# HGRN2 mixer schedule tightened to an 18-step period, with a stretched last head pair, moved routing slots, a shorter vector-row list and half-width factor products

A Trainium2 kernel in raw Bass, reviewed for correctness before it was run.

## The reference

~~~python
import math
import jax, jax.numpy as jnp
from jax import lax
import numpy as np
D_MODEL = 1024
BATCH = 1
SEQ = 256
DEPTH = 2
CHUNK = 64
N_MIXERS = 2
NORM_EPS = 1e-6
ATTN_HEADS = 16
ATTN_KV_HEADS = 4
ATTN_HEAD_DIM = 64
ATTN_GROUP = ATTN_HEADS // ATTN_KV_HEADS
ATTN_WINDOW = 128
WINDOW_CHUNKS = ATTN_WINDOW // CHUNK
ROPE_THETA = 10000.0
ATTN_IN_DIM = (ATTN_HEADS + 2 * ATTN_KV_HEADS) * ATTN_HEAD_DIM
HGRN_HEADS = 8
HGRN_KEY_DIM = D_MODEL // HGRN_HEADS
HGRN_VAL_DIM = D_MODEL // HGRN_HEADS
HGRN_IN_DIM = 4 * D_MODEL
PEER_HEADS = 8
PEER_N_KEYS = 128
PEER_N_EXPERTS = PEER_N_KEYS * PEER_N_KEYS
PEER_TOPK = 16
PEER_QUERY_DIM = 256
PEER_HALF = PEER_QUERY_DIM // 2
PEER_BLOCK = 128
N_ATTN_LAYERS = (DEPTH + N_MIXERS - 1) // N_MIXERS
N_HGRN_LAYERS = DEPTH // N_MIXERS
kernel_name = "hybrid_swa_hgrn2_peer_trunk"
def rmsnorm(x, gain):
    xf = x.astype(jnp.float32)
    y = xf * lax.rsqrt(jnp.mean(xf * xf, axis=-1, keepdims=True) + NORM_EPS)
    return (y * gain.astype(jnp.float32)).astype(x.dtype)
def rope_tables(seq):
    pos = jnp.arange(seq, dtype=jnp.float32)
    inv_freq = ROPE_THETA ** (-jnp.arange(0, ATTN_HEAD_DIM, 2, dtype=jnp.float32) / ATTN_HEAD_DIM)
    ang = pos[:, None] * inv_freq[None, :]
    return jnp.cos(ang)[None, :, None, :], jnp.sin(ang)[None, :, None, :]
def apply_rope(t, cos, sin):
    t1, t2 = jnp.split(t, 2, axis=-1)
    return jnp.concatenate([t1 * cos - t2 * sin, t2 * cos + t1 * sin], axis=-1)
def swa_attention(xn, w_in, sinks, w_out):
    B, S, _ = xn.shape
    nC = S // CHUNK
    qkv = xn @ w_in
    q, k, v = jnp.split(qkv, [ATTN_HEADS * ATTN_HEAD_DIM, (ATTN_HEADS + ATTN_KV_HEADS) * ATTN_HEAD_DIM], axis=-1)
    cos, sin = rope_tables(S)
    q = apply_rope(q.reshape(B, S, ATTN_HEADS, ATTN_HEAD_DIM).astype(jnp.float32), cos, sin)
    k = apply_rope(k.reshape(B, S, ATTN_KV_HEADS, ATTN_HEAD_DIM).astype(jnp.float32), cos, sin)
    v = v.reshape(B, S, ATTN_KV_HEADS, ATTN_HEAD_DIM).astype(jnp.float32)
    qc = q.reshape(B, nC, CHUNK, ATTN_KV_HEADS, ATTN_GROUP, ATTN_HEAD_DIM)
    kc = k.reshape(B, nC, CHUNK, ATTN_KV_HEADS, ATTN_HEAD_DIM)
    vc = v.reshape(B, nC, CHUNK, ATTN_KV_HEADS, ATTN_HEAD_DIM)
    def shift(t, j):
        return jnp.pad(t, ((0, 0), (j, 0), (0, 0), (0, 0), (0, 0)))[:, :nC]
    offsets = list(range(WINDOW_CHUNKS - 1, -1, -1))
    k_band = jnp.concatenate([shift(kc, j) for j in offsets], axis=2)
    v_band = jnp.concatenate([shift(vc, j) for j in offsets], axis=2)
    chunk_idx = jnp.arange(nC)[:, None]
    valid = jnp.concatenate([jnp.broadcast_to(chunk_idx >= j, (nC, CHUNK)) for j in offsets], axis=1)
    scores = jnp.einsum('bcqkgd,bcskd->bckgqs', qc, k_band) * (ATTN_HEAD_DIM ** -0.5)
    scores = jnp.where(valid[None, :, None, None, None, :], scores, -jnp.inf)
    sink = sinks.astype(jnp.float32).reshape(1, 1, ATTN_KV_HEADS, ATTN_GROUP, 1, 1)
    m = jnp.maximum(jnp.max(scores, axis=-1, keepdims=True), sink)
    p = jnp.exp(scores - m)
    probs = p / (jnp.sum(p, axis=-1, keepdims=True) + jnp.exp(sink - m))
    out = jnp.einsum('bckgqs,bcskd->bcqkgd', probs, v_band).reshape(B, S, ATTN_HEADS * ATTN_HEAD_DIM)
    return out.astype(xn.dtype) @ w_out
def hgrn2(xn, w_in, lower_bound, out_gain, w_out):
    B, S, _ = xn.shape
    nC = S // CHUNK
    q, f, i, g = jnp.split(xn @ w_in, 4, axis=-1)
    q = jax.nn.silu(q.astype(jnp.float32))
    gate = lower_bound + (1.0 - lower_bound) * jax.nn.sigmoid(f.astype(jnp.float32))
    log_f = jnp.log(gate)
    k = 1.0 - gate
    iv = i.astype(jnp.float32)
    def to_chunks(t, d):
        return t.reshape(B, nC, CHUNK, HGRN_HEADS, d).transpose(1, 0, 3, 2, 4)
    qs = to_chunks(q, HGRN_KEY_DIM)
    ks = to_chunks(k, HGRN_KEY_DIM)
    vs = to_chunks(iv, HGRN_VAL_DIM)
    bs = jnp.cumsum(to_chunks(log_f, HGRN_KEY_DIM), axis=-2)
    causal = jnp.tril(jnp.ones((CHUNK, CHUNK), dtype=bool))
    def step(state, inp):
        qc, kc, vc, bc = inp
        diff = bc[:, :, :, None, :] - bc[:, :, None, :, :]
        decay = jnp.exp(jnp.where(causal[:, :, None], diff, -jnp.inf))
        scores = jnp.einsum('bhtd,bhsd,bhtsd->bhts', qc, kc, decay)
        o = jnp.einsum('bhts,bhse->bhte', scores, vc) + jnp.einsum('bhtd,bhde->bhte', qc * jnp.exp(bc), state)
        b_last = bc[:, :, -1:, :]
        state = jnp.exp(b_last)[:, :, 0, :, None] * state + jnp.einsum('bhsd,bhse->bhde', kc * jnp.exp(b_last - bc), vc)
        return state, o
    state0 = jnp.zeros((B, HGRN_HEADS, HGRN_KEY_DIM, HGRN_VAL_DIM), jnp.float32)
    _, o = lax.scan(step, state0, (qs, ks, vs, bs))
    o = o.transpose(1, 0, 3, 2, 4).reshape(B, S, HGRN_HEADS, HGRN_VAL_DIM)
    o = rmsnorm(o, out_gain) * jax.nn.silu(g.astype(jnp.float32)).reshape(B, S, HGRN_HEADS, HGRN_VAL_DIM)
    return o.reshape(B, S, D_MODEL).astype(xn.dtype) @ w_out
def peer_ffn(xn, w_q, sub_keys, u_tab, v_tab):
    B, S, D = xn.shape
    xb_all = xn.reshape(-1, PEER_BLOCK, D)
    keys_f = sub_keys.astype(jnp.float32)
    def block(xb):
        q = (xb @ w_q).reshape(PEER_BLOCK, PEER_HEADS, 2, PEER_HALF).astype(jnp.float32)
        s = jnp.einsum('phcd,hckd->phck', q, keys_f)
        sv, si = lax.top_k(s, PEER_TOPK)
        cand = sv[:, :, 0, :, None] + sv[:, :, 1, None, :]
        cv, ci = lax.top_k(cand.reshape(PEER_BLOCK, PEER_HEADS, PEER_TOPK * PEER_TOPK), PEER_TOPK)
        i1 = jnp.take_along_axis(si[:, :, 0], ci // PEER_TOPK, axis=-1)
        i2 = jnp.take_along_axis(si[:, :, 1], ci % PEER_TOPK, axis=-1)
        expert = i1 * PEER_N_KEYS + i2
        gates = jax.nn.softmax(cv, axis=-1)
        u = u_tab[expert]
        act = jax.nn.gelu(jnp.einsum('pd,phkd->phk', xb, u).astype(jnp.float32), approximate=False)
        return jnp.einsum('phk,phkd->pd', (gates * act).astype(xb.dtype), v_tab[expert])
    return lax.map(block, xb_all).reshape(B, S, D)
def setup_inputs(seed: int = 0) -> dict:
    key = jax.random.key(seed)
    ks = jax.random.split(key, 16)
    f32 = jnp.float32
    nrm = lambda k, shape, scale: jax.random.normal(k, shape, f32) * scale
    return {
        'x': nrm(ks[0], (BATCH, SEQ, D_MODEL), 1.0),
        'mixer_norm': 1.0 + nrm(ks[1], (DEPTH, D_MODEL), 0.01),
        'attn_w_in': nrm(ks[2], (N_ATTN_LAYERS, D_MODEL, ATTN_IN_DIM), D_MODEL ** -0.5),
        'attn_sinks': nrm(ks[3], (N_ATTN_LAYERS, ATTN_HEADS), 0.5),
        'attn_w_out': nrm(ks[4], (N_ATTN_LAYERS, ATTN_HEADS * ATTN_HEAD_DIM, D_MODEL), (ATTN_HEADS * ATTN_HEAD_DIM) ** -0.5),
        'hgrn_w_in': nrm(ks[5], (N_HGRN_LAYERS, D_MODEL, HGRN_IN_DIM), D_MODEL ** -0.5),
        'hgrn_lb_raw': nrm(ks[6], (N_HGRN_LAYERS, HGRN_HEADS * HGRN_KEY_DIM), 0.5),
        'hgrn_out_norm': 1.0 + nrm(ks[7], (N_HGRN_LAYERS, HGRN_VAL_DIM), 0.01),
        'hgrn_w_out': nrm(ks[8], (N_HGRN_LAYERS, D_MODEL, D_MODEL), D_MODEL ** -0.5),
        'ffn_norm': 1.0 + nrm(ks[9], (DEPTH, D_MODEL), 0.01),
        'peer_w_q': nrm(ks[10], (DEPTH, D_MODEL, PEER_HEADS * PEER_QUERY_DIM), D_MODEL ** -0.5),
        'peer_sub_keys': nrm(ks[11], (DEPTH, PEER_HEADS, 2, PEER_N_KEYS, PEER_HALF), PEER_HALF ** -0.5),
        'peer_u': nrm(ks[12], (DEPTH, PEER_N_EXPERTS, D_MODEL), D_MODEL ** -0.5),
        'peer_v': nrm(ks[13], (DEPTH, PEER_N_EXPERTS, D_MODEL), D_MODEL ** -0.5),
        'final_norm': 1.0 + nrm(ks[14], (D_MODEL,), 0.01),
    }
def reference(x, mixer_norm, attn_w_in, attn_sinks, attn_w_out, hgrn_w_in, hgrn_lb_raw, hgrn_out_norm,
              hgrn_w_out, ffn_norm, peer_w_q, peer_sub_keys, peer_u, peer_v, final_norm):
    lb = jnp.cumsum(jax.nn.softmax(hgrn_lb_raw.astype(jnp.float32), axis=0), axis=0)
    lb = lb - lb[0]
    h = x
    for i in range(DEPTH):
        xn = rmsnorm(h, mixer_norm[i])
        j = i // N_MIXERS
        if i % N_MIXERS == 0:
            h = h + swa_attention(xn, attn_w_in[j], attn_sinks[j], attn_w_out[j])
        else:
            h = h + hgrn2(xn, hgrn_w_in[j], lb[j], hgrn_out_norm[j], hgrn_w_out[j])
        h = h + peer_ffn(rmsnorm(h, ffn_norm[i]), peer_w_q[i], peer_sub_keys[i], peer_u[i], peer_v[i])
    return rmsnorm(h, final_norm)
_drawn_inputs = setup_inputs
def setup_inputs(seed=0):
    import zlib
    import numpy as np
    out = dict(_drawn_inputs(seed))
    spreads = {}
    factors = {'mixer_norm': 6.552,
     'attn_sinks': 8.0,
     'hgrn_out_norm': 42.442,
     'ffn_norm': 25.16,
     'peer_sub_keys': 2.669,
     'peer_u': 2.932,
     'final_norm': 33.047}
    for name, (base, spread) in spreads.items():
        noise = np.random.default_rng([zlib.crc32(name.encode()), seed]).standard_normal(out[name].shape)
        drawn = base * np.exp(spread * noise) if base else spread * noise
        out[name] = __import__('jax').numpy.asarray(drawn.astype(out[name].dtype))
    for name, factor in factors.items():
        out[name] = (out[name] * factor).astype(out[name].dtype)
    return out
~~~

## The kernel before

This version passed the check below.

Parts that the change does not touch are left out, as marked.

~~~python
from contextlib import ExitStack
import numpy as np
import concourse.bass as bass
from concourse import mybir
F32 = mybir.dt.float32
U32 = mybir.dt.uint32
U8 = mybir.dt.uint8
ALU = mybir.AluOpType
ACT = mybir.ActivationFunctionType
AX = mybir.AxisListType.X
P = 128
TILES = 2
D = 1024
KT = D // P
EPS = 1e-6
HALF = 512
ITERS = 4
GQ, HD = 4, 64
QK = (GQ + 1) * HD
AW = (GQ + 2) * HD
AIN = KT * AW
CHUNK = 64
BLOCKED = -3e38
HH = 2
LEVELS = 7
PH, KEYS, TOPK = 8, 128, 16
EXPERTS = KEYS * KEYS
RH = 2
RHC = RH * 2
RING = 8
DIAGS = 4
PER = PH * TOPK
PHASES = 4
LOWEST = -3.4e38
HEAD = 8
ATTN_HEAD = 2
ATTN_PERIOD = 21
HGRN_PERIOD = 20
MIXED = 105
UNITS = 5
UNIT_HOMES = 3
CHUNKS = 6
FIRST_CHUNK = (0, 2, 3, 4, 5)
HEAD_EXP = (115, 124)
RESIDUAL = 32
class Pair:
    def __init__(self, pe, copy, score, dve, exp):
        self.pe, self.copy, self.score, self.dve, self.exp = pe, copy, score, dve, exp
def spread(*stretches):
    return tuple(q for a, b in stretches for q in range(a, b))
SECOND = (Pair(spread((4, 12)), 12, 13, spread((14, 20), (21, 26)), 22),
          Pair(spread((120, 128)), 0, 1, (3, 5) + spread((8, 12)) + (13, 15, 17, 19, 21), 14),
          Pair(spread((120, 128)), 0, 1, (3, 5) + tuple(range(8, 25, 2)), 17))
THIRD = (Pair(spread((20, 31)), 31, 32, spread((33, 39), (42, 45), (46, 48)), 43),
         Pair(spread((22, 28)), 28, 29, spread((32, 36)) + (37,) + spread((39, 43), (54, 56)), 44),
         Pair(spread((11, 26)), 26, 27, tuple(range(28, 49, 2)), 41))
FOURTH = (Pair(spread((50, 66)), 66, 67, (68,) + spread((70, 73), (75, 81)) + (88,), 85),
          Pair(spread((45, 57)), 57, 58, spread((59, 63)) + (74, 75, 77) + spread((79, 83)), 78),
          Pair(spread((36, 52)), 52, 53, tuple(range(54, 75, 2)), 67))
FIRST_HEAD_ONE = spread((3, 9)) + (10,)
HEAD_DVE = {0: tuple(range(111, 118)), 1: (118, 119, 120, 122, 123, 125, 126)}
class InOrder:
    def __init__(self, engine, done):
        self.engine, self.done, self.n = engine, done, 0
    def restart(self):
        self.engine.sem_clear(self.done)
        self.n = 0
    def __call__(self, instruction):
        self.n += 1
        instruction.then_inc(self.done, 1)
        self.engine.wait_ge(self.done, self.n)
def bands(ap, n):
    return ap.rearrange("p (n w) -> p n w", n=n)
def pair_plan(p, unit):
    return (SECOND, THIRD, FOURTH)[unit - 2][(p + 1) // 2]
HGRN_ROWS = (1, 5, 11, 13, 15, 17, 19, 21, 55, 56, 57, 75, 77, 93, 94, 96, 123, 126)
VECTOR_ROWS = ((1, 8, 11, 12, 27, 29, 38, 49, 53, 55, 57, 59, 63, 65, 66, 85, 123, 126), HGRN_ROWS, HGRN_ROWS,
               (1, 4, 6, 8, 10, 12, 14))
def vector_row(n):
    return n % PER in VECTOR_ROWS[n // PER]
def vector_rows(n):
    return sum(vector_row(m) for m in range(n))
def tensor_rows(n):
    return n - vector_rows(n)
def heads_at(tile, i):
    return i if tile == 0 else (3, 0, 1, 2)[i]
def hgrn_out_loads(n):
    return n + 1 if n < ITERS else n
def unit_part(x):
    n, s = x // 4, x % 4
    return ((1, 0), (1, 1), (0, 1), (0, 0))[s] if n == ITERS else (s // 2, s % 2)
def unit_load(x):
    return x if x < 16 else {16: 14, 17: 15, 18: 13}[x] if x < 19 else x - 3
def unit_home(load):
    return load % UNIT_HOMES if load < 16 else (load + 1) % UNIT_HOMES
def loads_into_home(load):
    return sum(unit_home(m) == unit_home(load) for m in range(load + 1))
def factors_before(tile, i):
    per = LEVELS + 1
    return i * per if tile == 0 else ITERS * per + i * (per + 1)
def scores_before(tile, i):
    return (tile * ITERS + i) * (LEVELS + 1)
def trunk(nc, x, cos, sin, masks_attn, masks_hgrn, ident_in, iota_in, gains, mixer_gain, sinks, lb_raw, out_gain,
          attn_in, attn_out, hgrn_in, hgrn_out, route_w, experts, out):
    with ExitStack() as ctx:
        def sb(name, shape, dtype=F32):
            return ctx.enter_context(nc.sbuf_tensor(name, shape, dtype))
        def ps(name, shape):
            return ctx.enter_context(nc.psum_tensor(name, shape, F32))
        def sem(name):
            return ctx.enter_context(nc.semaphore(name))
        ring = sb("ring", [P, RING * 2 * D])
        wmix = sb("wmix", [P, UNIT_HOMES + 1, 2 * D])
        wroute = sb("wroute", [P, ITERS, (KT + 1) * RHC * P])
        h = sb("h", [P, TILES, D])
# ... lines 116 to 178 left out
        part = cut(mix)
        hkq = part(4 * P)
        hk, hq = hkq[:, 0:2 * P], hkq[:, 2 * P:4 * P]
        sufpre = part(4 * P)
        suf, pre = sufpre[:, 0:2 * P], sufpre[:, 2 * P:4 * P]
        kq = bands(part(2 * 4 * P), 2)
        scT = part(2 * P)
# ... lines 186 to 266 left out
        h_proj, h_act, h_gs, h_odd = sem("h_proj"), sem("h_act"), sem("h_gs"), sem("h_odd")
        h_factors, h_score = sem("h_factors"), sem("h_score")
        h_decayed, h_decayedT_ps, h_decayedT = sem("h_decayed"), sem("h_decayedT_ps"), sem("h_decayedT")
        h_o, h_sq, h_ims, h_rstd = sem("h_o"), sem("h_sq"), sem("h_ims"), sem("h_rstd")
# ... lines 271 to 274 left out
        ROPE = ((cos_t, cos), (sin_t, sin))
        EARLY = ((amask, masks_attn), (sink_t[:], sinks.to_broadcast([P, 4 * GQ])))
        LATE = ((lbr[:], lb_raw), (iota16[:], iota_in.to_broadcast([P, TOPK])), (hmask[:], masks_hgrn),
# ... lines 278 to 320 left out
        def _(sp):
# ... lines 322 to 355 left out
            for to, of in ROPE:
                sp.dma_start(to, of).then_inc(rope_in, 16)
            half = AIN // 2
            sp.dma_start(win0(0)[:, 0:half], attn_in[0][:, 0:half]).then_inc(wattn0_in[0], 16)
# ... lines 360 to 372 left out
            for to, of in LATE:
                sp.dma_start(to, of).then_inc(late_in, 16)
            load_route(0, 1)
            load_route(0, 2)
# ... lines 377 to 401 left out
        def _(pool):
# ... lines 403 to 407 left out
            for n in range(PHASES * PER):
# ... lines 409 to 422 left out
                if late < 0:
                    pool.indirect_dma_start(
                        out=ring[:, k * 2 * D:(k + 1) * 2 * D], out_offset=None, in_=experts,
                        in_offset=bass.IndirectOffsetOnAxis(ap=idx[:, q:q + 1], axis=0),
                    ).then_inc(slot_in[k], 16)
                else:
                    pool.indirect_dma_start(
                        out=u_rows(k), out_offset=None, in_=half_experts,
                        in_offset=bass.IndirectOffsetOnAxis(ap=late_idx[:, 0, late:late + 1], axis=0),
                    ).then_inc(slot_in[k], 16)
            for j in range(2):
                pool.indirect_dma_start(
                    out=v_rows(slot_of(PHASES * PER - 2 + j)), out_offset=None, in_=half_experts,
                    in_offset=bass.IndirectOffsetOnAxis(ap=late_idx[:, 1, j:j + 1], axis=0),
                ).then_inc(late_v[j], 16)
        @block.scalar
        def _(act):
            link = InOrder(act, act_done)
            def copy(to, of, scale=1.0):
                return act.activation(to, of, ACT.Copy, scale=scale)
            def norm_squares(k, tile):
                act.activation(xn[:, tile], h[:, tile], ACT.Square, accum_out=ss[:]).then_inc(ss_ready, 1)
# ... lines 445 to 475 left out
            def attention(i, r):
# ... lines 477 to 488 left out
                elif r == 32:
                    act.wait_ge(a_oT_ps, n + 1)
                    copy(a_oT(n), bands(ab[:, 0, 256:512], 2)).then_inc(a_oT_ready, 1)
            def hgrn(tile, i, r):
                n = tile * ITERS + i
                if r == 14:
# ... lines 495 to 548 left out
            def beside(p, q):
                tile = 1 - own_tile(p)
                if q == 2 and p:
                    act.wait_ge(h_ready, evacuations(p))
                    norm_squares(norm_at(p, 0), tile)
                elif q == 3 and p:
                    norm_sqrt(norm_at(p, 0), rstd[:])
                elif q == 6 and p == 3:
                    act.wait_ge(norm_done, norm_at(3, 0) + 1)
                    copy(mix[:, D:2 * D], y[:]).then_inc(gain_kept, 1)
                elif p == 0 and q < 2:
                    stash_qkv(q + 2)
                elif p == 0 and q == 2:
                    route_copy(1, 2)
                elif p == 0 and q == FIRST_HEAD_ONE[3] + 2:
                    route_exp(1)
                elif q == 85 and p == 0:
                    act.wait_ge(lb_zero, 1)
                    act.activation(lbe[:], lbp[:], ACT.Exp).then_inc(lb_exp, 1)
                for unit in range(2, UNITS):
                    if q == pair_plan(p, unit).copy:
                        route_copy(p * UNITS + unit, 0)
                    elif q == pair_plan(p, unit).exp:
                        route_exp(p * UNITS + unit)
                if p == 3:
                    return
                for i in range(ITERS):
                    if p == 0:
                        attention(i, q - ATTN_HEAD - ATTN_PERIOD * i)
                    else:
                        hgrn(tile, i, q - HEAD - HGRN_PERIOD * i)
                if q == MIXED + 2:
                    act.wait_ge(h_ready, evacuations(p) + 1)
                    norm_squares(norm_at(p, 1), tile)
                elif q == MIXED + 5:
                    norm_sqrt(norm_at(p, 1), rroute[:, tile:tile + 1])
                u = (p + 1) * UNITS
                if q == MIXED + 4:
                    route_copy(u, 0)
                elif q == MIXED + 5:
                    route_copy(u, 1)
                elif q == MIXED + 9:
                    route_copy(u + 1, 2)
                for unit in range(2):
                    if q == HEAD_EXP[unit]:
                        route_exp(u + unit)
            act.dma_start(ident[:], ident_in).then_inc(ident_sem, 16)
            act.dma_start(gainT[:], mixer_gain).then_inc(gainT_in, 16)
            for to, of in EARLY:
                act.dma_start(to, of).then_inc(early_in, 16)
            warm_table(0)
            act.wait_ge(x0_in, 16)
            norm_squares(0, 0)
            norm_sqrt(0, rstd[:])
            v0(0)
            qk0(0)
            v0(1)
            exp0(0)
            qk0(1)
            v0(2)
            pT0(0)
# ... lines 610 to 649 left out
        def _(dve):
# ... lines 651 to 707 left out
                dve.wait_ge(a_score, g + 1)
                side = bands(sm[:, g % 2 * HALF:(g % 2 + 1) * HALF], GQ)
                for half in range(2):
                    last = dve.scalar_tensor_tensor(side[:, half:GQ:2], bands(banks0(g)[2 - half][:, 0:2 * P], 2), HD ** -0.5,
                                                    amask[:, 0:128].unsqueeze(1).broadcast_to([P, 2, P]), ALU.mult, ALU.add)
                link(last)
                shifts(g, g, side)
            def attention(i, r):
                n = ITERS + i
                w = 192
                if r == 8:
                    rotate(n, 1, stash[:, i])
                elif r == 9:
                    rotated(n)
                elif r == 17:
                    dve.wait_ge(a_score, n + 1)
                    for half, bank in ((0, ab[:, 1]), (1, cbank[:])):
                        last = dve.scalar_tensor_tensor(
                            prob[:, half:GQ:2, 2 * P - w:2 * P], bands(bank[:, 0:2 * w], 2),
                            HD ** -0.5, amask[:, 128:320].unsqueeze(1).broadcast_to([P, 2, w]), ALU.mult, ALU.add)
                    link(last)
                elif r == 18:
                    shifts(n, i, prob[:, :, 2 * P - w:2 * P])
                elif r == 22:
                    denominators(n)
                elif r == 25:
                    dve.wait_ge(a_pT_ps, ITERS + 2 * i + 2)
                    dve.tensor_copy(pT[:, HALF:D], cbank[:]).then_inc(a_pT_dve, 1)
                elif r == 29:
                    weigh(n, ab[:, 0])
            def produce(level):
                to = kq[:, level % 2]
                if level == 1:
                    dve.tensor_tensor(to[:, 2 * P:4 * P], hq, pre, ALU.mult).then_inc(h_factors, 1)
                else:
                    dve.tensor_tensor(to, hkq, sufpre, ALU.mult).then_inc(h_factors, 1)
            def extend(tile, i, level):
                dve.wait_ge(h_factors, factors_before(tile, i) + level + 1)
                b = 1 << (level - 1)
                blocks = 2 * P // (2 * b)
                pv = pre.rearrange("p (n two b) -> p n two b", two=2, b=b)
                sv_ = suf.rearrange("p (n two b) -> p n two b", two=2, b=b)
                link(dve.tensor_tensor(sv_[:, :, 0], sv_[:, :, 0], pv[:, :, 1, b - 1:b].broadcast_to([P, blocks, b]), ALU.mult))
                link(dve.tensor_tensor(pv[:, :, 1], pv[:, :, 1], pv[:, :, 0, b - 1:b].broadcast_to([P, blocks, b]), ALU.mult))
            def consume(tile, i, level):
                dve.wait_ge(h_score, scores_before(tile, i) + level + 1)
                side = (cbank[:], ab[:, 1])[level % 2][:, 0:256]
                if level == LEVELS:
                    return dve.tensor_copy(bands(scT, 2)[0:CHUNK, :, CHUNK:P], bands(side, 2)[0:CHUNK, :, CHUNK:P])
                return dve.copy_predicated(bands(scT, 2), hmask[:, level].unsqueeze(1).broadcast_to([P, 2, P]), bands(side, 2))
            def hgrn(tile, i, r):
                n = tile * ITERS + i
                if r == 15:
                    dve.wait_ge(h_act, n + 1)
                    dve.memset(suf, 1.0)
                    dve.tensor_scalar(hk, pre, -1.0, 1.0, ALU.mult, ALU.add)
                    dve.tensor_tensor(bands(hq, HH), ab[:, :, 0:P], sig_q(tile), ALU.mult).then_inc(h_factors, 1)
                    dve.wait_ge(h_factors, factors_before(tile, i) + 1)
                    produce(1)
                    extend(tile, i, 1)
                elif r == 16:
                    dve.tensor_tensor(gg(tile), ab[:, :, 3 * P:4 * P], gg(tile), ALU.mult).then_inc(h_gs, 1)
                elif 17 <= r <= 22:
                    level = r - 15
                    link(consume(tile, i, level - 2))
                    produce(level)
                    extend(tile, i, level)
                elif r == 23:
                    link(consume(tile, i, 6))
                    if tile == 0:
                        dve.tensor_tensor(k_decayed(tile), bands(hk, HH), bands(suf, HH), ALU.mult).then_inc(h_decayed, 1)
                    else:
                        dve.tensor_tensor(kq[:, 0, 2 * P:4 * P], hq, pre, ALU.mult).then_inc(h_factors, 1)
                elif r == 24:
                    consume(tile, i, 7).then_inc(h_odd, 1)
# ... lines 783 to 928 left out
            def beside(p, q):
# ... lines 930 to 932 left out
                    if vector_rows(p * PER):
                        dve.wait_ge(v_added, vector_rows(p * PER))
                    add_up(tile, acc[:])
                elif q == 3 and p:
                    norm_ims(norm_at(p, 0))
                elif q == 4 and p == 3:
                    norm_scale(norm_at(p, 0), tile, rstd[:], 5)
                elif q == 4 and p:
                    norm_plain(norm_at(p, 0), tile)
                elif q in (6, 7) and p in (1, 2):
                    gained(norm_at(p, 0), 0, 1, q - 6, ab[:, q - 6])
                if p == 0 and q in FIRST_HEAD_ONE:
                    route_head(1, FIRST_HEAD_ONE.index(q))
                if p == 0 and q == 84:
                    dve.tensor_tensor(lbp[:], lbr[:], lbr[:], ALU.subtract).then_inc(lb_zero, 1)
                elif p == 0 and q == 87:
                    dve.wait_ge(lb_exp, 1)
                    link(dve.reciprocal(lbp[:], lbe[:]))
                    link(dve.tensor_tensor(lbe[:], lbe[:], lbp[:], ALU.mult))
                    link(dve.tensor_tensor(lb[:], lbe[:], lbe[:], ALU.subtract))
                    dve.tensor_scalar(one_lb[:], lb[:], -1.0, 1.0, ALU.mult, ALU.add).then_inc(lb_ready, 1)
                for unit in range(2, UNITS):
                    if q in pair_plan(p, unit).dve:
                        route_pair(p * UNITS + unit, pair_plan(p, unit).dve.index(q))
                if p == 3:
                    return
                for i in range(ITERS):
                    if p == 0:
                        attention(i, q - ATTN_HEAD - ATTN_PERIOD * i)
                    else:
                        hgrn(tile, i, q - HEAD - HGRN_PERIOD * i)
                if q == MIXED:
                    if p == 0:
                        dve.wait_ge(a_outproj, 2 * ITERS)
                    else:
                        dve.wait_ge(h_outproj, p * ITERS)
                    add_up(tile, y[:])
                    if p == 0:
                        link(dve.memset(scT, 0.0))
                elif q == MIXED + 2:
                    gained(norm_at(p, 1), 1, 2 + (p + 1) // 2, 0, ab[:, 0])
                    gained(norm_at(p, 1), 1, 2 + (p + 1) // 2, 1, ab[:, 1])
                elif q == MIXED + 4:
                    norm_ims(norm_at(p, 1))
                elif q == MIXED + 5:
                    norm_scale(norm_at(p, 1), tile, rroute[:, tile:tile + 1], p + 2)
                for unit in range(2):
                    if q in HEAD_DVE[unit]:
                        route_head((p + 1) * UNITS + unit, HEAD_DVE[unit].index(q))
            norm_ims(0)
            norm_plain(0, 0)
            dve.wait_ge(gainT_in, 16)
            gained(0, 0, 0, 0, ab[:, 0])
            gained(0, 0, 0, 1, ab[:, 1])
            dve.wait_ge(rope_in, 16 * len(ROPE))
            rope0(0)
            dve.wait_ge(early_in, 16 * len(EARLY))
            rope0(1)
            mask0(0)
            denominators(0)
            mask0(1)
# ... lines 994 to 1038 left out
            dve.scalar_tensor_tensor(xn[:, 1, HALF:D], acc[:, HALF:D], rstd[:], mix[:, D + HALF:2 * D], ALU.mult, ALU.mult).then_inc(norm_done, 1)
        @block.tensor
        def _(pe):
            def transposes(of, half, to):
                for c in range(4):
                    at_ = (half * 4 + c) * P
                    last = nc.tensor.transpose(to[:, c * P:(c + 1) * P], of[:, at_:at_ + P], ident[:])
                last.then_inc(xT_ps, 1)
            def project_qkv(to, side, w, ks):
                for k in ks:
                    last = nc.tensor.matmul(to[:, 0:AW], xTs[:, side, k], w[:, k * AW:(k + 1) * AW], start=k == 0, stop=k == KT - 1)
                if ks[-1] == KT - 1:
                    last.then_inc(a_proj, 1)
            def transpose_qk(n, bank):
                pe.wait_ge(a_rope, n + 1)
                for c in range(3):
                    last = nc.tensor.transpose(bank[:, c * P:(c + 1) * P], rqk(n)[:, c * P:(c + 1) * P], ident[:])
                last.then_inc(a_qkT_ps, 1)
            def project_out(n, c, j, w):
                last = nc.tensor.matmul(y[:, j * HALF:(j + 1) * HALF], a_oT(n)[:, c],
                                        w[:, c * D + j * HALF:c * D + (j + 1) * HALF], start=n % ITERS == 0 and c == 0, stop=True,
                                        skip_group_check=True)
# ... lines 1061 to 1086 left out
            def s0(g):
# ... lines 1088 to 1090 left out
                for c in range(GQ):
                    rows = slice(c % 2 * HD, c % 2 * HD + HD)
                    last = nc.tensor.matmul(banks0(g)[2 - c % 2][:, c // 2 * P:(c // 2 + 1) * P], qkT(g)[rows, c // 2 * P:(c // 2 + 1) * P],
                                            qkT(g)[rows, 2 * P:3 * P], start=True, stop=True)
                last.then_inc(a_score, 1)
            def pt0(g):
                pe.wait_ge(a_exp, g + 1)
                side = sm[:, g % 2 * HALF:(g % 2 + 1) * HALF]
                for c in range(GQ):
                    last = nc.tensor.transpose(banks0(g)[1][:, c * P:(c + 1) * P], side[:, c * P:(c + 1) * P], ident[:])
                last.then_inc(a_pT_ps, 1)
            def o0(g):
                pe.wait_ge(a_pT_act, g + 1)
                for c in range(GQ):
                    last = nc.tensor.matmul(banks0(g)[2][:, c * HD:(c + 1) * HD], pT_head[:, g % 2 * HALF + c * P:g % 2 * HALF + (c + 1) * P], vA[:, g],
                                            start=True, stop=True)
                last.then_inc(a_o, 1)
            def ot(n, bank):
                pe.wait_ge(a_on_ready, n + 1)
                for c in range(2):
                    last = nc.tensor.transpose(bank[:, 256 + c * P:256 + (c + 1) * P], a_on(n)[:, c], ident[:])
                last.then_inc(a_oT_ps, 1)
            def out0(g, order=((0, 0), (0, 1), (1, 0), (1, 1))):
# ... lines 1114 to 1117 left out
            def attention(i, r):
# ... lines 1119 to 1122 left out
                elif r in (15, 16):
# ... lines 1124 to 1126 left out
                    for g in range(2 * (r - 15), 2 * (r - 15) + 2):
                        bank = (ab[:, 1], cbank)[g % 2]
                        rows = slice(g % 2 * HD, g % 2 * HD + HD)
                        q = qkT(n)[rows, g // 2 * P:(g // 2 + 1) * P]
                        at_ = g // 2 * w
                        nc.tensor.matmul(bank[:, at_:at_ + CHUNK], q, kA[rows, i], start=True, stop=True)
                        last = nc.tensor.matmul(bank[:, at_ + w - P:at_ + w], q, qkT(n)[rows, 2 * P:3 * P], start=True, stop=True)
                    if r == 16:
                        last.then_inc(a_score, 1)
                elif r in (22, 23):
                    pe.wait_ge(a_exp, n + 1)
                    bank = (ab[:, 1], cbank)[r - 22]
                    for g in range(2 * (r - 22), 2 * (r - 22) + 2):
                        for b in range(2):
                            to = (g % 2 * 2 + b) * P
                            last = nc.tensor.transpose(bank[:, to:to + P], prob[:, g, b * P:(b + 1) * P], ident[:])
                    last.then_inc(a_pT_ps, 1)
                elif r in (27, 28):
                    pe.wait_ge(a_pT_act, n + 1)
                    pe.wait_ge(a_pT_dve, i + 1)
                    for g in range(2 * (r - 27), 2 * (r - 27) + 2):
                        to = ab[:, 0, g * HD:(g + 1) * HD]
                        nc.tensor.matmul(to, pT[:, g * 2 * P:(g * 2 + 1) * P], vA[:, i], start=True, stop=False)
                        last = nc.tensor.matmul(to, pT[:, (g * 2 + 1) * P:(g * 2 + 2) * P], stash[:, i, QK:AW], start=False, stop=True)
                    if r == 28:
                        last.then_inc(a_o, 1)
# ... lines 1153 to 1158 left out
            def project(n, r):
# ... lines 1160 to 1166 left out
                for u in range(2):
# ... lines 1168 to 1171 left out
                    for c in range(3):
                        for k in range(KT // 2):
# ... lines 1174 to 1179 left out
                            if c < 2:
                                last = nc.tensor.matmul(ab[:, j, c * P:(c + 1) * P], w[:, k, c * P:(c + 1) * P], xTs[:, 0, key],
                                                        start=first, stop=end, skip_group_check=True)
                            else:
                                last = nc.tensor.matmul(ab[:, j, 2 * P:4 * P], xTs[:, 0, key], w[:, k, 2 * P:4 * P],
                                                        start=first, stop=end, skip_group_check=True)
                                if k == KT // 2 - 1:
                                    last.then_inc(h_proj, 1)
            def scores(tile, i, level):
                pe.wait_ge(h_factors, factors_before(tile, i) + level + 1)
                if level == 1:
                    pe.wait_ge(h_gs, tile * ITERS + i + 1)
                for j in range(HH):
                    own = slice(j * P, (j + 1) * P)
                    keys = hk[:, own] if level < 2 else kq[:, level % 2, own]
                    queries = hq[:, own] if level == 0 else kq[:, level % 2, 2 * P + j * P:2 * P + (j + 1) * P]
                    last = nc.tensor.matmul((cbank[:], ab[:, 1])[level % 2][:, own], keys, queries, start=True, stop=True)
                last.then_inc(h_score, 1)
            def hgrn(tile, i, r):
                n = tile * ITERS + i
                if 0 <= r < 14:
# ... lines 1201 to 1203 left out
                elif r == 24 and tile == 0:
                    pe.wait_ge(h_decayed, i + 1)
                    for j in range(HH):
                        last = nc.tensor.transpose(cbank[:, j * P:(j + 1) * P], k_decayed(tile)[:, j], ident[:])
                    last.then_inc(h_decayedT_ps, 1)
                elif r == 26:
                    pe.wait_ge(h_odd, n + 1)
                    if tile == 0:
                        pe.wait_ge(h_decayedT, i + 1)
                        for j in range(HH):
                            nc.tensor.matmul(cbank[:, j * P:(j + 1) * P], k_decayedT(tile)[:, j], hv(tile)[:, j], start=True, stop=True)
                    else:
                        pe.wait_ge(h_factors, factors_before(tile, i) + LEVELS + 2)
                    for j in range(HH):
                        own = slice(j * P, (j + 1) * P)
                        to = cbank[:, 256 + j * P:256 + (j + 1) * P]
                        last = nc.tensor.matmul(to, scT[:, own], hv(tile)[:, j], start=True, stop=tile == 0)
                        if tile == 1:
                            last = nc.tensor.matmul(to, kq[:, 0, 2 * P + j * P:2 * P + (j + 1) * P], state[:, heads_at(tile, i), own],
                                                    start=False, stop=True)
                    last.then_inc(h_o, 1)
                elif r == 31:
                    pe.wait_ge(h_on_ready, n + 1)
                    for j in range(HH):
                        last = nc.tensor.transpose(cbank[:, j * P:(j + 1) * P], h_on(tile)[:, j], ident[:])
                    last.then_inc(h_oT_ps, 1)
                elif 33 <= r < 37:
                    c, j = (r - 33) // 2, (r - 33) % 2
                    if r == 33:
                        pe.wait_ge(h_oT_ready, n + 1)
                        pe.wait_ge(whgrn_out_in, 16 * hgrn_out_loads(n))
                    last = nc.tensor.matmul(y[:, j * HALF:(j + 1) * HALF], h_oT(tile)[:, c],
                                            wmix[:, UNIT_HOMES, c * D + j * HALF:c * D + (j + 1) * HALF], start=i == 0 and c == 0, stop=True,
                                            skip_group_check=True)
# ... lines 1238 to 1243 left out
            def broadcast_gain(row):
                for k in range(KT):
                    last = nc.tensor.matmul(y[:, k * P:(k + 1) * P], ident[0:HD, row * KT + k:row * KT + k + 1].broadcast_to([HD, P]),
                                            gain_rows[:], start=True, stop=True, skip_group_check=True)
                last.then_inc(gain_ready, 1)
            def route_project(u, c, ks):
                if ks[0] == 0 and opens_chunk(u, c):
                    route_begin(u, c)
                for k in ks:
                    last = nc.tensor.matmul(bank_of(u, c), weights_of(u)[:, (k * RHC + c) * P:(k * RHC + c + 1) * P], xTs[:, 1, k],
                                            start=k == 0, stop=k == KT - 1)
                if ks[-1] == KT - 1 and closes_chunk(u, c):
# ... lines 1256 to 1269 left out
            def route_scores(u, cs):
                pe.wait_ge(r_qT, chunk_of(u, cs[0]) + 1)
                for c in cs:
                    last = nc.tensor.matmul(bank_of(u, c), rqT[:, c], weights_of(u)[:, (KT * RHC + c) * P:(KT * RHC + c + 1) * P], start=True, stop=True)
                last.then_inc(r_score, 1)
            def pair_projects(p, unit, q):
# ... lines 1276 to 1281 left out
            def foreground(n):
# ... lines 1283 to 1292 left out
                if n == 3 * PER + RESIDUAL:
                    pe.wait_ge(v_added, vector_rows(PHASES * PER))
                    for j in range(2):
                        nc.tensor.matmul(acc[:, j * HALF:(j + 1) * HALF], ident[:], h[:, 1, j * HALF:(j + 1) * HALF],
                                         start=False, stop=True, skip_group_check=True)
                for j in range(2):
                    last = nc.tensor.matmul(acc[:, j * HALF:(j + 1) * HALF], diag[:, m % DIAGS], v_rows(k)[:, j * HALF:(j + 1) * HALF],
                                            start=n % PER == 0, stop=True, skip_group_check=True)
                    if n == PHASES * PER - 1 and j == 0:
                        last.then_inc(half_rows, 1)
                last.then_inc(slots_free, 1)
            def beside(p, q):
                tile = 1 - own_tile(p)
                if p == 0 and q in (1, 2):
                    route_project(1, q + 1, range(KT))
                elif p == 0 and q == 3:
                    route_scores(1, (2, 3))
                if p in (1, 2):
                    if q == 5:
                        pe.wait_ge(norm_done, norm_at(p, 0) + 1)
                    if q in (5, 6):
                        transposes(xn[:, tile], q - 5, ab[:, q - 5])
                    elif q == HEAD:
                        pe.wait_ge(xT_mix, 2 * p + 4)
                for unit in range(2 if p == 0 else 3, UNITS):
                    pair_projects(p, unit, q)
                for unit in range(2, UNITS):
                    if q == pair_plan(p, unit).score:
                        route_scores(p * UNITS + unit, range(RHC))
                if p == 3:
                    if q == 2:
                        broadcast_gain(2)
                    return
                for i in range(ITERS):
                    if p == 0:
                        attention(i, q - ATTN_HEAD - ATTN_PERIOD * i)
                    else:
                        hgrn(tile, i, q - HEAD - HGRN_PERIOD * i)
                u = (p + 1) * UNITS
                if q == MIXED + 2:
                    broadcast_gain((p + 1) // 2)
                if q == MIXED + 1:
                    pe.wait_ge(h_ready, evacuations(p) + 1)
                    transposes(h[:, tile], 0, ab[:, 0])
                    transposes(h[:, tile], 1, ab[:, 1])
                elif q == MIXED + 3:
                    route_project(u, 0, range(KT))
                elif q == MIXED + 4:
                    route_project(u, 1, range(KT))
                elif q == MIXED + 5:
                    route_scores(u, (0,))
                elif q == MIXED + 6:
                    route_scores(u, (1,))
                elif q in (MIXED + 7, MIXED + 8):
                    route_project(u + 1, q - MIXED - 5, range(KT))
                elif q == MIXED + 10:
                    route_scores(u + 1, (2, 3))
                if q >= PER - 8:
                    pair_projects(p + 1, 2, q)
            pe.wait_ge(zeros_ready, 1)
            for _ in range(4):
                nc.tensor.matmul(rbank[:], zeros[:, 0:P], zeros[:, 0:HALF], start=True, stop=True)
            pe.wait_ge(ident_sem, 16)
            pe.wait_ge(norm_done, 1)
            transposes(xn[:, 0], 0, ab[:, 0])
            transposes(xn[:, 0], 1, ab[:, 1])
            p0(0, 0)
            p0(0, 1)
# ... lines 1361 to 1414 left out
def shape_constants():
# ... lines 1416 to 1425 left out
    s_, t_ = np.arange(P)[:, None], np.arange(P)[None, :]
    hgrn = [s_ == t_]
    for level in range(LEVELS - 1):
        b = 1 << level
        hgrn.append((s_ // (2 * b) == t_ // (2 * b)) & (s_ % (2 * b) < b) & (t_ % (2 * b) >= b))
    return {
        "cos": np.ascontiguousarray(cos, np.float32), "sin": np.ascontiguousarray(sin, np.float32),
        "masks_attn": attn, "masks_hgrn": np.ascontiguousarray(np.stack(hgrn, 1).astype(np.uint8)),
        "ident_in": np.eye(P, dtype=np.float32), "iota_in": np.arange(TOPK, dtype=np.float32)[None],
    }
# ... lines 1436 to 1457 left out
_ORDER = ["x", "cos", "sin", "masks_attn", "masks_hgrn", "ident_in", "iota_in", "gains", "mixer_gain", "sinks", "lb_raw", "out_gain",
          "attn_in", "attn_out", "hgrn_in", "hgrn_out", "route_w", "experts"]
def kernel(**inputs):
# ... lines 1461 to 1465 left out
    args = [nc.dram_tensor(n, arrays[n].shape, mybir.dt.from_np(arrays[n].dtype), kind="ExternalInput").ap() for n in _ORDER]
    args.append(nc.dram_tensor("out", (TILES, P, D), F32, kind="ExternalOutput").ap())
# ... lines 1468 to 1471 left out
~~~

## The change

The change shortens the critical path of the two HGRN phases. Head pairs start every 18 steps instead of 20, and the steps the last pair gains are spread over its DVE-heavy level chain through `STEPS`, so it still finishes just before `MIXED`. The routing slots of units 3 and 4 and the rows that DVE accumulates are moved around the new layout. Each level product from 2 upward now computes only the key columns and query columns that the level's mask will keep, which halves that DVE work.

~~~diff
--- before.py
+++ after.py
@@ -34,9 +34,9 @@
 LOWEST = -3.4e38
 HEAD = 8
 ATTN_HEAD = 2
 ATTN_PERIOD = 21
-HGRN_PERIOD = 20
+HGRN_PERIOD = 18
 MIXED = 105
 UNITS = 5
 UNIT_HOMES = 3
 CHUNKS = 6
@@ -51,12 +51,12 @@
 SECOND = (Pair(spread((4, 12)), 12, 13, spread((14, 20), (21, 26)), 22),
           Pair(spread((120, 128)), 0, 1, (3, 5) + spread((8, 12)) + (13, 15, 17, 19, 21), 14),
           Pair(spread((120, 128)), 0, 1, (3, 5) + tuple(range(8, 25, 2)), 17))
 THIRD = (Pair(spread((20, 31)), 31, 32, spread((33, 39), (42, 45), (46, 48)), 43),
-         Pair(spread((22, 28)), 28, 29, spread((32, 36)) + (37,) + spread((39, 43), (54, 56)), 44),
+         Pair(spread((20, 28)), 28, 29, spread((32, 36)) + (37, 39, 40, 52, 53, 55, 57), 42),
          Pair(spread((11, 26)), 26, 27, tuple(range(28, 49, 2)), 41))
 FOURTH = (Pair(spread((50, 66)), 66, 67, (68,) + spread((70, 73), (75, 81)) + (88,), 85),
-          Pair(spread((45, 57)), 57, 58, spread((59, 63)) + (74, 75, 77) + spread((79, 83)), 78),
+          Pair(spread((40, 52)), 52, 53, (58, 70, 71, 73, 75, 76, 78, 81, 82, 84, 87), 80),
           Pair(spread((36, 52)), 52, 53, tuple(range(54, 75, 2)), 67))
 FIRST_HEAD_ONE = spread((3, 9)) + (10,)
 HEAD_DVE = {0: tuple(range(111, 118)), 1: (118, 119, 120, 122, 123, 125, 126)}
 class InOrder:
@@ -72,17 +72,21 @@
 def bands(ap, n):
     return ap.rearrange("p (n w) -> p n w", n=n)
 def pair_plan(p, unit):
     return (SECOND, THIRD, FOURTH)[unit - 2][(p + 1) // 2]
-HGRN_ROWS = (1, 5, 11, 13, 15, 17, 19, 21, 55, 56, 57, 75, 77, 93, 94, 96, 123, 126)
+HGRN_ROWS = (1, 5, 11, 13, 15, 17, 19, 21, 35, 53, 56, 71, 123, 126)
 VECTOR_ROWS = ((1, 8, 11, 12, 27, 29, 38, 49, 53, 55, 57, 59, 63, 65, 66, 85, 123, 126), HGRN_ROWS, HGRN_ROWS,
                (1, 4, 6, 8, 10, 12, 14))
 def vector_row(n):
     return n % PER in VECTOR_ROWS[n // PER]
 def vector_rows(n):
     return sum(vector_row(m) for m in range(n))
 def tensor_rows(n):
     return n - vector_rows(n)
+STEPS = {r + (0 if r < 15 else min((r - 14) // 2, 6)): r for r in range(40)}
+def hgrn_step(i, q):
+    at_ = q - HEAD - HGRN_PERIOD * i
+    return STEPS.get(at_, -1) if i == ITERS - 1 else at_
 def heads_at(tile, i):
     return i if tile == 0 else (3, 0, 1, 2)[i]
 def hgrn_out_loads(n):
     return n + 1 if n < ITERS else n
@@ -575,9 +579,9 @@
                 for i in range(ITERS):
                     if p == 0:
                         attention(i, q - ATTN_HEAD - ATTN_PERIOD * i)
                     else:
-                        hgrn(tile, i, q - HEAD - HGRN_PERIOD * i)
+                        hgrn(tile, i, hgrn_step(i, q))
                 if q == MIXED + 2:
                     act.wait_ge(h_ready, evacuations(p) + 1)
                     norm_squares(norm_at(p, 1), tile)
                 elif q == MIXED + 5:
@@ -734,14 +738,17 @@
                     dve.wait_ge(a_pT_ps, ITERS + 2 * i + 2)
                     dve.tensor_copy(pT[:, HALF:D], cbank[:]).then_inc(a_pT_dve, 1)
                 elif r == 29:
                     weigh(n, ab[:, 0])
+            def needed(of, b):
+                return bass.AP(tensor=of.tensor, offset=of.offset, ap=[list(of.ap[0]), [2 * P + b, 2], [2 * b, P // b], [1, b]])
             def produce(level):
                 to = kq[:, level % 2]
                 if level == 1:
                     dve.tensor_tensor(to[:, 2 * P:4 * P], hq, pre, ALU.mult).then_inc(h_factors, 1)
                 else:
-                    dve.tensor_tensor(to, hkq, sufpre, ALU.mult).then_inc(h_factors, 1)
+                    b = 1 << (level - 1)
+                    dve.tensor_tensor(needed(to, b), needed(hkq, b), needed(sufpre, b), ALU.mult).then_inc(h_factors, 1)
             def extend(tile, i, level):
                 dve.wait_ge(h_factors, factors_before(tile, i) + level + 1)
                 b = 1 << (level - 1)
                 blocks = 2 * P // (2 * b)
@@ -959,9 +966,9 @@
                 for i in range(ITERS):
                     if p == 0:
                         attention(i, q - ATTN_HEAD - ATTN_PERIOD * i)
                     else:
-                        hgrn(tile, i, q - HEAD - HGRN_PERIOD * i)
+                        hgrn(tile, i, hgrn_step(i, q))
                 if q == MIXED:
                     if p == 0:
                         dve.wait_ge(a_outproj, 2 * ITERS)
                     else:
@@ -1326,9 +1333,9 @@
                 for i in range(ITERS):
                     if p == 0:
                         attention(i, q - ATTN_HEAD - ATTN_PERIOD * i)
                     else:
-                        hgrn(tile, i, q - HEAD - HGRN_PERIOD * i)
+                        hgrn(tile, i, hgrn_step(i, q))
                 u = (p + 1) * UNITS
                 if q == MIXED + 2:
                     broadcast_gain((p + 1) // 2)
                 if q == MIXED + 1:
~~~

## The check

The check is the build for the chip, then a run in the instruction-level simulator with its race detector on. The run must end, and the outputs must be finite and agree with the reference within bounds. The ways it can end:

A. it passes
B. a data race: two accesses to the same memory (SBUF, PSUM or DRAM) that nothing orders, a PSUM bank conflict among them
C. a semaphore race: a wait that different increments can meet, or an increment or clear that is not ordered with a wait and can change what the wait sees
D. deadlock or hang: instructions wait on each other for ever, whether the build finds the cycle, the simulator stops, or the run times out
E. NaN or inf turns up in an output or on the way
F. wrong values: finite, but they differ from the reference by more than the check allows
G. a read of memory that was never written or still holds another tile's data, or an access out of bounds
H. the build refuses the kernel: no space, an operand or instruction that the hardware rules do not allow, or a check of the builder such as low-precision accumulation
I. the chip stops the program with an error

## The review, before the run

**`needed` geometry.** For level L, b = 2^(L-1). The pattern is [258,2],[4,64],[1,2] at level 2 and [320,2],[128,2],[1,64] at level 7. It names keys with s % 2b < b and queries with t % 2b >= b, across both heads. That is what `hmask[:, level]` keeps, and level 7 copies only rows 0:64 and columns 64:128. The pattern has three free dimensions; the Trainium skill's scalar-operand page for the DVE gives this layout three 3-D patterns, so it should encode.

**Stale columns.** The matmuls still read all of `kq[:, level % 2, own]`. A bad key column spoils only its output partition, and a bad query column only its output column. `copy_predicated` or the level 7 slice drops both. On the first head pair, half of `kq[:, 0]` and half the keys of `kq[:, 1]` hold whatever `mix` held before. `mix` appears shared with attention, since `scT` needs a memset after it. The stale values should therefore be finite, but the attention layout is not shown.

**`kq` reuse.** `consume(level - 2)` waits on `h_score` before `produce(level)` writes the same half. PE waits on `h_factors`. The counts stay 8 per head pair, 9 in tile 1. Safe.

**Period 18 on PE.** Steps r of pair i and r-18 of pair i+1 now share a q, with pair i issued first.
- `cbank`: level 0 of i+1 (assumed at r=15) meets r=33 of i, which first waits on `h_oT_ready`. Safe.
- `gg`, `hv`, `pre`: the last projection of i+1 (r=13) meets r=31 of i, which first waits on `h_on_ready`. ACT's rewrite behind `h_proj` is therefore ordered. Safe.
- `ab[:, 0]`: projection restarts at r=18 of i, after level 1's wait on `h_gs`. Safe.
- Output weights: r=36 of i meets r=0 of i+2, issued in that order. No cycle seen.

**`ab[:, 1]`, the least trusted place.** With units taken as (head, half) and 14 steps, the second head's projection should start at r=7. Under period 20 that was r=27 of the previous pair, after PE's `pe.wait_ge(h_odd, n + 1)` at r=26. Now it is r=25, before that wait, while DVE's `consume(tile, i, 7)` reads `ab[:, 1]` at r=24. The order must now come from a wait inside `project` or from the foreground row's dependence on DVE. The name `h_odd` suggests a release of the odd bank, and 18 is the smallest period that puts this start after r=24. The lines are hidden, so a PSUM race remains possible.

**`STEPS`.** The map is one-to-one: 15→15, 16→17, 24→29, 26→32, 36→42. Pair 3 starts at q=62, so r=36 falls at q=104, as before. All three engines use `hgrn_step`. Unlisted steps return -1, which no visible branch matches.

**Routing slots.** Both new DVE tuples have 11 entries. The exps (42 and 80) follow index 6 (40 and 78) and precede index 10 (57 and 87). `rbank` reuse at q=20 and q=40 follows index 3 (9 and 35), no tighter than the p=3 plan. Unit 3 finishes 7 steps before row 64, the same margin as unit 2 in phase 0. Copy and score follow the last projection.

**Weight-load order.** PE's route and unit waits keep their relative order: units 0–3, route 3, units 4–7, route 4. The route wait at q=20 now precedes the release of unit 3 at q=21. That could deadlock only if SP loads unit 6 before that route block, which is unlikely.

**Vector rows.** All shown counts derive from `vector_row`, so 14 rows instead of 18 stay consistent.

**Numerics.** The kept products are unchanged.

Chances: A 67%, B 15%, C 2%, D 6%, E 3%, F 3%, G 2%, H 2%, I 0%.
Forecast: A.

## The result

The version produced NaN or inf.

~~~text
NonfiniteError: cbank has 10560 nonfinite elements, 32.2265625%
~~~

## The repair

A later version passed the same check. Against the failing version:

~~~diff
--- before.py
+++ after.py
@@ -969,18 +969,19 @@
                     else:
                         hgrn(tile, i, hgrn_step(i, q))
                 if q == MIXED:
                     if p == 0:
                         dve.wait_ge(a_outproj, 2 * ITERS)
                     else:
                         dve.wait_ge(h_outproj, p * ITERS)
                     add_up(tile, y[:])
                     if p == 0:
+                        dve.memset(kq, 0.0)
                         link(dve.memset(scT, 0.0))
                 elif q == MIXED + 2:
                     gained(norm_at(p, 1), 1, 2 + (p + 1) // 2, 0, ab[:, 0])
                     gained(norm_at(p, 1), 1, 2 + (p + 1) // 2, 1, ab[:, 1])
                 elif q == MIXED + 4:
                     norm_ims(norm_at(p, 1))
                 elif q == MIXED + 5:
                     norm_scale(norm_at(p, 1), tile, rroute[:, tile:tile + 1], p + 2)
                 for unit in range(2):
~~~

## Why

**Cause.** The failing version replaced `dve.tensor_tensor(to, hkq, sufpre, ALU.mult)` with a product through `needed(...)`. From level 2 on, that writes half of the key columns and half of the query columns of `kq[:, level % 2]`. PE's `scores` was not narrowed: it still reads all 128 key columns and all 128 query columns of each head.

**Order of events.** On the first head pair of the first HGRN phase, level 0 uses `hk` and `hq`. Level 1 uses `hk` and writes the whole query half of `kq[:, 1]`. Level 2 is the first to read a factor that is only partly written.

There b = 2. Keys with s % 4 < 2 and queries with t % 4 >= 2 are fresh. The other 64 keys and 64 queries of each head hold whatever lay in `kq` before. A matmul sums over all partitions, so one non-finite value in a key column spoils a whole output partition of that head. One in a query column spoils a whole output column.

**The message.** 10560 elements at 32.2265625% means 32768 were counted, which is 128 x 256. That is the size of `(cbank[:], ab[:, 1])[level % 2][:, 0:256]`, which `consume` reads. Even levels go to `cbank`, so the bank fits level 2. It fits levels 4 and 6 too, but their stale columns are subsets of level 2's, so level 2 is the likely one.

Had every stale column spoiled its whole output partition or column, level 2 would give 2 * (128 * 128 - 64 * 64) = 24576, or 75%. So part of the old contents gave finite results. Had keys alone or queries alone spoiled whole output partitions or columns, the count would be a multiple of 128. 10560 / 128 is 82.5, so whole partitions or columns spoiled from one side alone do not account for it.

**Why it does not heal.** Levels 2, 4 and 6 together never write the `kq[:, 0]` keys with s % 4 >= 2, s % 16 >= 8 and s % 64 >= 32, 16 in each head. Levels 3, 5 and 7 likewise leave 16 keys per head of `kq[:, 1]` unwritten. Later pairs would go on reading these.

**The repair.** It adds one line, `dve.memset(kq, 0.0)`, at `q == MIXED` of phase 0. It stands after the wait for `a_outproj` and before any HGRN factor. Every unwritten column then starts at zero and holds either that zero or finite products of earlier levels or pairs. The period of 18, `STEPS`, the moved routing slots, the shorter row list and `needed` itself are unchanged in the version that passed, so none of them fails the check once `kq` is initialised.

**Cure or silence.** The entries that `hmask[:, level]` and the level 7 slice keep come only from fresh columns. By the code, the spoiled scores were discarded and `scT` was not changed by them. The repair removes the non-finite intermediates at their source; the kept values should be the same with or without it. No run compares the two outputs.

**Not settled.** The stale contents are not shown. They may be very large finite leftovers, such as values of the size of `BLOCKED = -3e38`, whose products overflow. The result does not say how the 10560 divides between heads.

## On a chip

Probably only the checker objects: by the code, the spoiled scores are dropped by `copy_predicated` or the level 7 slice. They do not linger in `cbank`, since each later matmul group printed there begins with `start=True`; the Trainium skill's PSUM page says such a first matmul overwrites rather than adds. No run on a chip is shown, and none shows how `copy_predicated` treats NaN in unselected lanes there.

## The review in hindsight

The review found the exact place and then let it go. It wrote that half of `kq[:, 0]` and half the keys of `kq[:, 1]` hold "whatever `mix` held before", and continued: "The stale values should therefore be finite, but the attention layout is not shown." E got 3%.

The support offered was that `mix` "appears shared with attention, since `scT` needs a memset after it". Finiteness does not follow from that. `consume` fills `scT` only where a mask or slice selects, so `scT` needs zeros whatever was there before. The memset's place after the `a_outproj` wait hints that the memory is shared, but it does not show that attention wrote those bytes, and still less that it wrote the bytes of `kq`.

The printed lines were enough to make this the main risk. No printed line initialises `kq`, `scores` reads it in full, and the product that had always filled it before use was the one narrowed. Sharing memory also promises nothing about size: the constant `BLOCKED = -3e38` suggests that values near overflow are in use.

The proof that bad columns reach only discarded outputs is sound by the code. It settles wrong values, but not non-finite values on the way.

## What to carry to other kernels

When a write is narrowed to the part that a later mask keeps, find every reader of the buffer and compare its extent with the new write. If a reader still takes the whole, something must initialise the rest before the first trip. Discarding the result later does not help where intermediates are checked for NaN and inf: a matmul spreads one bad operand column over a whole row or column of its output. An old buffer's contents count as finite only when the line that wrote those bytes is found and its values are known to be finite, and too small for the products to overflow.
